# A change to a kernel

A Trainium2 kernel in Tile. Each change is traced through the code before it is run; then its result is given, and at the end why.

## The inputs

From the reference program:

~~~python
D_MODEL = 1024
BATCH = 1
SEQ = 1024
DEPTH = 1
N_BRANCHES = 4
BRANCH_WIDTH = 512
RMS_EPS = 1e-6
S5_GROUP = 16
S5_GROUPS = BRANCH_WIDTH // S5_GROUP
S5_STATE = 64
S5_DT_MIN = 1e-3
S5_DT_MAX = 1e-1
POOL_WINDOWS = (2, 4, 8, 16)
POOL_GROUP = BRANCH_WIDTH // len(POOL_WINDOWS)
SCONV_WIDTH = 3
MLSTM_HEADS = 4
MLSTM_HEAD_DIM = BRANCH_WIDTH // MLSTM_HEADS
MLSTM_CONV_WIDTH = 4
MLSTM_CHUNK = 64
MLSTM_F_BIAS_LO = 3.0
MLSTM_F_BIAS_HI = 6.0
IN_SIZES = (BRANCH_WIDTH, BRANCH_WIDTH,
            BRANCH_WIDTH, BRANCH_WIDTH,
            BRANCH_WIDTH, BRANCH_WIDTH, BRANCH_WIDTH, BRANCH_WIDTH,
            2 * BRANCH_WIDTH, BRANCH_WIDTH, BRANCH_WIDTH, MLSTM_HEADS, MLSTM_HEADS, BRANCH_WIDTH,
            N_BRANCHES * D_MODEL)
N_IN = sum(IN_SIZES)
kernel_name = 'hybrid_s5_pool_sconv_mlstm_gated_parallel'
_first_inputs = setup_inputs
_narrow_inputs = setup_inputs
~~~

The reference program's inputs, by name, type and shape:

~~~text
x: float32 [1, 1024, 1024]
norm_pre_w: float32 [1, 1024]
norm_post_w: float32 [1, 1024]
w_in: float32 [1, 1024, 10760]
s5_A_re: float32 [1, 32, 64]
s5_A_im: float32 [1, 32, 64]
s5_log_dt: float32 [1, 32]
s5_B_re: float32 [1, 32, 64, 16]
s5_B_im: float32 [1, 32, 64, 16]
s5_C_re: float32 [1, 32, 16, 64]
s5_C_im: float32 [1, 32, 16, 64]
s5_D: float32 [1, 512]
s5_w_glu: float32 [1, 512, 512]
pool_w: float32 [1, 4, 128, 128]
pool_scale: float32 [1, 512]
sconv_w: float32 [1, 3, 512]
mlstm_conv_w: float32 [1, 4, 1024]
mlstm_b_i: float32 [1, 4]
mlstm_b_f: float32 [1, 4]
mlstm_norm_w: float32 [1, 512]
w_branch: float32 [1, 4, 512, 1024]
w_out: float32 [1, 1024, 1024]
~~~

## The kernel

This version passes the check below. Parts that the changes do not touch are left out, as marked.

~~~python
import math
from contextlib import ExitStack
import concourse.bass as bass
import concourse.tile as tile
from concourse import mybir
from concourse._compat import with_exitstack
from concourse.masks import make_identity
F32 = mybir.dt.float32
F32R = mybir.dt.float32r
I32 = mybir.dt.int32
AF = mybir.ActivationFunctionType
ALU = mybir.AluOpType
PSUM = bass.MemoryType.PSUM
DRAM = bass.MemoryType.DRAM
P = 128
T = 1024
D = 1024
W = 512
HALF = 512
EPS = 1e-6
C_S5U, C_S5Z, C_PU, C_PZ = 0, 512, 1024, 1536
C_SX, C_SB, C_SC, C_SZ = 2048, 2560, 3072, 3584
C_QK, C_V, C_O, C_IF, C_MZ, C_G = 4096, 5120, 5632, 6144, 6152, 6664
AHEAD = 100
WARM = 14
GATES = tuple((b, d) for b in (3, 0, 1, 2) for d in (0, 2, 4, 6))
EARLY = ((0,), (1,), (2,), (3, 4))
ORDER = (3, 0, 1, 2)
PACE = 2
ML_TICKS = 3
DMA_SCRATCH = 1024
CFG = {"wr": 4, "w": 8, "ws": 3, "u": 3, "g": 12, "m": 4, "mm": 5, "sd": 3, "g2": 17}
MAGIC = 12582912.0
LOG2E = 1.4426950408889634
LN2_HI = 0.693359375
LN2_LO = -2.12194440e-4
TWO_PI = 2.0 * math.pi
# ... lines 38 to 40 left out
ATANH = [1.0 / (2 * k + 1) for k in range(9)]
class Kern:
    def __init__(self, ctx, tc, io):
        self.ctx, self.tc, self.nc, self.io = ctx, tc, tc.nc, io
        self.n = 0
    def nm(self, s):
        self.n += 1
        return f"{s}_{self.n}"
    def setup(self):
        tc, nc, ctx = self.tc, self.nc, self.ctx
        pool = lambda name, bufs=1, **kw: ctx.enter_context(tc.tile_pool(name=name, bufs=bufs, **kw))
        self.const = pool("const")
        self.bp = pool("blk", 14)
        self.wp = Tags(pool("wp"), CFG)
        self.gp = Tags(pool("gp"), CFG)
        self.mmp = pool("mm", CFG["mm"], space=PSUM)
        self.sdp = pool("sd", CFG["sd"], space=PSUM)
        self.dr = pool("dr", 1, space=DRAM)
        self.g2 = None
        self.sides = []
        self.ident = self.const.tile([P, P], F32, name="ident")
        make_identity(nc, self.ident)
        self.tri = self.const.tile([P, P], F32, name="tri")
        nc.gpsimd.memset(self.tri, 1.0)
        nc.gpsimd.affine_select(out=self.tri, in_=self.tri, pattern=[[1, P]], compare_op=ALU.is_ge,
                                fill=0.0, base=0, channel_multiplier=-1)
        warm = self.const.tile([P, 1], F32, name="warm")
        nc.vector.memset(warm, 1.0)
        nc.scalar.activation(out=warm, in_=warm, func=AF.Sqrt)
        d = lambda name, shape: self.dr.tile(shape, F32, name=name)
# ... lines 71 to 76 left out
    def blk(self, shape, dt, name):
        return self.bp.tile(shape, dt, tag="blk", name=self.nm(name))
    def slot(self, name, shape=(P, HALF), dt=F32, two=False):
        if two:
            return self.g2.tile(list(shape), dt, tag="g2", name=self.nm(name))
        return self.gp.tile(list(shape), dt, tag="g", name=self.nm(name))
    def stage(self, name, shape=(P, HALF)):
        return self.gp.tile(list(shape), F32, tag="m", name=self.nm(name))
    def u(self, name, shape=(P, HALF)):
        return self.wp.tile(list(shape), F32, tag="u", name=self.nm(name))
    def bank(self, name, shape=(P, HALF)):
        return self.mmp.tile(list(shape), F32, tag="mm", name=self.nm(name))
    def side(self, shape, name):
        return self.sdp.tile(shape, F32, tag="sd", name=self.nm(name))
    def tick(self, n=1):
        for _ in range(n):
            self.sides = [g for g in self.sides if next(g, self) is not self]
    def drain(self):
        while self.sides:
            self.tick()
    def ahead(self):
        return self.tc.high_priority(AHEAD)
    def split(self, src, hi, lo, hi_eng="act", lo_eng="pool"):
        nc = self.nc
        if hi_eng == "act":
            nc.scalar.activation(out=hi, in_=src, func=AF.Copy)
        else:
            nc.vector.tensor_copy(out=hi, in_=src)
        eng = nc.gpsimd if lo_eng == "pool" else nc.vector
        eng.tensor_tensor(out=lo, in0=src, in1=hi.bitcast(F32), op=ALU.subtract)
    def wsplit(self, src, kt=4):
        hi = self.wp.tile([P, kt, P], F32R, tag="w", name=self.nm("whi"))
        lo = self.wp.tile([P, kt, P], F32R, tag="w", name=self.nm("wlo"))
        self.split(src, hi, lo)
        return hi, lo
    def wraw(self, src, kt=4):
        raw = self.wp.tile([P, kt, P], F32, tag="wr", name=self.nm("raw"))
        self.nc.sync.dma_start(out=raw, in_=src.rearrange("(k p) c -> p k c", p=P))
        return raw
    def wload(self, src, kt=4):
        return self.wsplit(self.wraw(src, kt), kt)
    def mm3(self, out, w, x, kt=4, more=False):
        n, last = 0, 3 * kt - 1
        for a, b in ((w[0], x[0]), (w[0], x[1]), (w[1], x[0])):
            for k in range(kt):
                self.nc.tensor.matmul(out=out, lhsT=a(k), rhs=b(k), start=(n == 0 and not more), stop=(n == last),
                                      skip_group_check=more)
                n += 1
    @staticmethod
    def ks(pair):
        return tuple((lambda k, t=t: t[:, k, :]) for t in pair)
    def strassen(self, c1, c2, dest, func=AF.Copy, left=None, right=None):
        nc = self.nc
        w = self.io["w_in"][0] if left is None else left
        B = right or self.B
        tt = nc.vector.tensor_tensor
        raw = {}
        with self.ahead():
            for k in (1, 2):
                for i, c in ((1, c1), (2, c2)):
                    raw[i, k] = self.wraw(w[(k - 1) * HALF:k * HALF, c:c + P])
        def prod(src, key, name, ps=None):
            with self.ahead():
                wt = self.wsplit(src)
            more = ps is not None
            if not more:
                ps = self.bank(name)
            self.mm3(ps, self.ks(wt), self.ks(B[key]), more=more)
            self.tick()
            return ps
        def put(i, hf, ps, other=None, op=ALU.add):
            with self.ahead():
                out, view = dest(i, hf)
                if other is None:
                    nc.scalar.activation(out=out, in_=view(ps), func=func)
                    return
                a, b = (other, ps) if op == ALU.subtract else (ps, other)
                tt(out=out, in0=view(a), in1=view(b), op=op)
                if func != AF.Copy:
                    nc.scalar.activation(out=out, in_=out, func=func)
        def add(name, a, b):
            with self.ahead():
                t = self.u(name)
                tt(out=t, in0=a, in1=b, op=ALU.add)
            return t
        def s_tile(name, a, b, op):
            with self.ahead():
                t = self.wp.tile([P, 4, P], F32, tag="ws", name=self.nm(name))
                tt(out=t, in0=a, in1=b, op=op)
            return t
        pa = prod(raw[1, 1], "11", "p1")
        with self.ahead():
            p1 = self.u("p1")
            nc.scalar.activation(out=p1, in_=pa, func=AF.Copy)
        s3 = s_tile("s3", raw[1, 1], raw[2, 1], ALU.subtract)
        pc = prod(s3, "t3", "p7")
        s1 = s_tile("s1", raw[2, 1], raw[2, 2], ALU.add)
        s2 = s_tile("s2", s1, raw[1, 1], ALU.subtract)
        u2 = add("u2", prod(s2, "t2", "p6"), p1)
        u3 = add("u3", pc, u2)
        prod(raw[1, 2], "21", "p2", pa)
        put(0, 0, pa)
        pe = prod(s1, "t1", "p5")
        put(1, 1, pe, u3)
        s4 = s_tile("s4", raw[1, 2], s2, ALU.subtract)
        put(1, 0, prod(raw[2, 2], "t4", "p4"), u3, ALU.subtract)
        prod(s4, "22", "p3", pe)
        put(0, 1, pe, u2)
    def rstd(self, pool, ssq, n, inv, tag):
        nc = self.nc
        v = pool.tile([P, n], F32, tag=tag + "v", name=self.nm("rv"))
        r = pool.tile([P, n], F32, tag=tag + "r", name=self.nm("rr"))
        t = pool.tile([P, n], F32, tag=tag + "t", name=self.nm("rt"))
# ... lines 190 to 192 left out
        if n == 1:
            nc.vector.scalar_tensor_tensor(out=t, in0=r, scalar=v, in1=r, op0=ALU.mult, op1=ALU.mult)
        else:
            nc.vector.tensor_tensor(out=t, in0=r, in1=r, op=ALU.mult)
            nc.vector.tensor_tensor(out=t, in0=t, in1=v, op=ALU.mult)
# ... lines 198 to 200 left out
    def phase0(self):
        nc, io = self.nc, self.io
        x, wpre = io["x"], io["norm_pre_w"]
        names = ("11", "12", "21", "22")
        self.B = {n: (self.blk([P, 4, HALF], F32R, "bh" + n), self.blk([P, 4, HALF], F32R, "bl" + n)) for n in names}
        self.wv, self.wo = [], []
        wb = self.blk([P, D], F32, "wpre")
        self.warm_up()
        xs = {}
        def load(t, parts):
            xs[t] = self.blk([P, 2, D], F32, "x")
            n = D // parts
            for i in range(parts):
                nc.sync.dma_start(out=xs[t][:, 0, i * n:(i + 1) * n], in_=x[0, t * P:(t + 1) * P, i * n:(i + 1) * n])
        E = mybir.EngineType
        with self.tc.manual_schedule(engines={E.SP, E.Activation, E.DVE, E.Pool}):
            load(0, 2)
            nc.sync.dma_start(out=wb, in_=wpre.partition_broadcast(P))
            raw = [self.wp.tile([P, HALF], F32, tag="wr" if k < 4 else "ws", name=self.nm("raw")) if k < 7 else self.stage("raw")
                   for k in range(8)]
            hl = []
            for k in range(8):
                two = k < 6
                hl.append((self.slot("o2h", dt=F32R, two=two), self.slot("o2l", dt=F32R, two=two)))
            self.wv = hl
            def fetch(k):
                nc.sync.dma_start(out=raw[k], in_=io["w_in"][0, k * P:(k + 1) * P, C_V:C_V + HALF])
            def hi(k):
                nc.scalar.activation(out=hl[k][0], in_=raw[k], func=AF.Copy)
            def lo(k, eng):
                eng.tensor_tensor(out=hl[k][1], in0=raw[k], in1=hl[k][0].bitcast(F32), op=ALU.subtract)
            ve, po = nc.vector, nc.gpsimd
            for k in range(4):
                fetch(k)
            load(1, 1)
            for k in range(4, 8):
                fetch(k)
            self.norm(0, xs[0], wb)
            for k in range(3):
                hi(k)
# ... lines 241 to 245 left out
            lo(3, ve)
            self.norm(1, xs[1], wb)
            for k in range(4, 8):
                hi(k)
                lo(k, po if k % 2 == 0 else ve)
            self.turn(1, xs[1])
        for t in range(2, 8):
# ... lines 253 to 255 left out
    def warm_up(self):
        nc = self.nc
        z = self.u("z")
        nc.vector.memset(z, 0.0)
        ps = self.bank("warm")
        for _ in range(WARM):
            nc.tensor.matmul(out=ps, lhsT=z[:, 0:P].bitcast(mybir.dt.bfloat16)[:, 0:P], rhs=z.bitcast(mybir.dt.bfloat16)[:, 0:HALF], start=True, stop=True)
    def norm(self, t, xh, wb):
        nc = self.nc
        xt, hn = xh[:, 0, :], xh[:, 1, :]
        ssq = self.const.tile([P, 1], F32, name=self.nm("ssq"))
        if t == 0:
            sq = self.const.tile([P, 2], F32, name="ssq2")
# ... lines 269 to 278 left out
    def turn(self, t, xh):
        nc = self.nc
        hn = xh[:, 1, :]
        for kk in range(2):
            ps = self.side([P, 4, P], "tp")
            for k in range(4):
                c = (kk * 4 + k) * P
                nc.tensor.transpose(out=ps[:, k, :], in_=hn[:, c:c + P], identity=self.ident)
            bh, bl = self.B[f"{kk + 1}{t // 4 + 1}"]
            s = slice((t % 4) * P, (t % 4 + 1) * P)
            nc.scalar.activation(out=bh[:, :, s], in_=ps, func=AF.Copy)
            nc.vector.tensor_tensor(out=bl[:, :, s], in0=ps, in1=bh[:, :, s].bitcast(F32), op=ALU.subtract)
    def wload_o2(self, c0, k, alloc):
        nc = self.nc
        raw = self.wp.tile([P, HALF], F32, tag="wr", name=self.nm("raw"))
        nc.sync.dma_start(out=raw, in_=self.io["w_in"][0, k * P:(k + 1) * P, c0:c0 + HALF])
        hi, lo = alloc("o2h"), alloc("o2l")
        self.split(raw, hi, lo)
        return hi, lo
    def proj_o2(self, ws, t):
        ps = self.bank("o2")
        s = slice((t % 4) * P, (t % 4 + 1) * P)
        hh, hl = ((lambda k, i=i: self.B[f"{k // 4 + 1}{t // 4 + 1}"][i][:, k % 4, s]) for i in range(2))
        n = 0
        for k0 in (0, 4):
            for a, wi in ((hh, 0), (hl, 0), (hh, 1)):
                for k in range(k0, k0 + 4):
                    self.nc.tensor.matmul(out=ps, lhsT=a(k), rhs=ws[k][wi], start=(n == 0), stop=(n == 23))
                    n += 1
        return ps
    def combos(self):
        nc = self.nc
        B = self.B
# ... lines 312 to 317 left out
        for k in range(4):
# ... lines 319 to 332 left out
            for key, t in (("t2", t2), ("t3", t3), ("t1", t1)):
                self.split(t, B[key][0][:, k, :], B[key][1][:, k, :], lo_eng="dve" if key == "t2" else "pool")
            full[k] = t2
        return full
    def combos_last(self, full):
        nc, B = self.nc, self.B
        del B["12"]
        B["t4"] = (self.blk([P, 4, HALF], F32R, "bht4"), self.blk([P, 4, HALF], F32R, "blt4"))
        f = lambda key, i, k: B[key][i][:, k, :].bitcast(F32)
        for k in range(4):
            t = full[k]
            nc.vector.tensor_tensor(out=t, in0=t, in1=f("21", 0, k), op=ALU.subtract)
            nc.vector.tensor_tensor(out=t, in0=t, in1=f("21", 1, k), op=ALU.subtract)
            self.split(t, B["t4"][0][:, k, :], B["t4"][1][:, k, :], lo_eng="dve")
    def load_vectors(self):
        nc, io = self.nc, self.io
        rows = self.const.tile([52, P], F32, name="vrows")
        nc.sync.dma_start(out=rows[0:32, :], in_=io["mlstm_conv_w"][0].rearrange("k (t c) -> (k t) c", c=P))
        nc.sync.dma_start(out=rows[32:44, :], in_=io["sconv_w"][0].rearrange("k (t c) -> (k t) c", c=P))
        nc.sync.dma_start(out=rows[44:48, :], in_=io["pool_scale"][0].rearrange("(t c) -> t c", c=P))
        nc.sync.dma_start(out=rows[48:52, :], in_=io["mlstm_norm_w"][0].rearrange("(t c) -> t c", c=P))
        ps = self.side([P, 512], "vps")
        nc.tensor.transpose(out=ps[:, 0:52], in_=rows, identity=self.ident[0:52, 0:52])
        self.vec = self.const.tile([P, 52], F32, name="vec")
        nc.vector.tensor_copy(out=self.vec, in_=ps[:, 0:52])
    def if_weights(self):
        nc = self.nc
        raw = self.u("ifraw", (P, 8, 8))
        nc.sync.dma_start(out=raw, in_=self.io["w_in"][0, :, C_IF:C_IF + 8].rearrange("(k p) c -> p k c", p=P))
        self.wif = []
        for kk in range(2):
            w = self.wp.tile([P, 4, P], F32R, tag="w", name=f"wif{kk}")
            r = raw[:, kk * 4:kk * 4 + 4, :]
            nc.gpsimd.memset(w.bitcast(F32), 0.0)
            nc.vector.tensor_copy(out=w[:, :, 0:8], in_=r)
            nc.vector.tensor_tensor(out=w[:, :, 8:16], in0=r, in1=w[:, :, 0:8].bitcast(F32), op=ALU.subtract)
            self.wif.append(w)
    def if_proj(self):
        nc = self.nc
        self.ifsb = []
        for hf in range(2):
            ps = self.bank("ifp")
            n = 0
            for i in range(2):
                for k in range(8):
                    nc.tensor.matmul(out=ps, lhsT=self.wif[k // 4][:, k % 4, :], rhs=self.B[f"{k // 4 + 1}{hf + 1}"][i][:, k % 4, :],
                                     start=(n == 0), stop=(n == 15))
                    n += 1
            sb = self.u("ifsb", (16, HALF))
            nc.scalar.activation(out=sb, in_=ps[0:16, :], func=AF.Copy)
            self.ifsb.append(sb)
    def mlstm_gates(self):
        nc, io = self.nc, self.io
        ct = lambda shape, name: self.const.tile(shape, F32, name=name)
        tp = self.side([P, 8, 16], "iftp")
        for c in range(8):
            nc.tensor.transpose(out=tp[:, c, :], in_=self.ifsb[c // 4][:, (c % 4) * P:(c % 4 + 1) * P], identity=self.ident[0:16, 0:16])
        ifs = self.u("ifs", (P, 8, 16))
        nc.vector.tensor_copy(out=ifs, in_=tp)
        bias = ct([P, 8], "ifb")
        nc.sync.dma_start(out=bias[:, 0:4], in_=io["mlstm_b_i"].partition_broadcast(P))
        nc.sync.dma_start(out=bias[:, 4:8], in_=io["mlstm_b_f"].partition_broadcast(P))
        gt = ct([P, 8, 8], "gt")
        nc.vector.tensor_tensor(out=gt, in0=ifs[:, :, 0:8], in1=ifs[:, :, 8:16], op=ALU.add)
        nc.vector.tensor_tensor(out=gt, in0=gt, in1=bias.unsqueeze(1).to_broadcast([P, 8, 8]), op=ALU.add)
        gi, gf = gt[:, :, 0:4], gt[:, :, 4:8]
        na, e, z, z2, q, lf = (ct([P, 8, 4], n) for n in ("na", "le", "lz", "lz2", "lq", "lf"))
        nc.vector.scalar_tensor_tensor(out=na, in0=gf, scalar=-1.0, in1=gf, op0=ALU.mult, op1=ALU.min)
        nc.scalar.activation(out=e, in_=na, func=AF.Exp)
# ... lines 402 to 430 left out
        sm = self.const.tile([4, 16], F32, name="sm")
        nc.vector.memset(sm, 0.0)
        self.mrow, self.srow = (self.dr.tile([4, T], F32, name=n) for n in ("mrow", "srow"))
        smscr = self.dr.tile([4, 16], F32, name="smscr")
        last = lambda t, a, b: cv(t)[:, a:b, P - 1:P]
        prev = None
        for hf in range(2):
# ... lines 438 to 441 left out
            M = self.slot("Mrow", (4, HALF))
# ... lines 443 to 460 left out
        for c in range(8):
            nc.tensor.transpose(out=mps[:, c, :], in_=rows["M", c // 4][:, (c % 4) * P:(c % 4 + 1) * P], identity=self.ident[0:4, 0:4])
        self.enm = ct([P, 8, 4], "enm")
        nc.vector.tensor_tensor(out=self.enm, in0=mps, in1=bt, op=ALU.add)
        nc.scalar.activation(out=self.enm, in_=self.enm, func=AF.Exp, scale=-1.0)
        nc.sync.dma_start(out=smscr, in_=sm)
        smb = ct([P, 4, 16], "smb")
        nc.sync.dma_start(out=smb, in_=smscr.partition_broadcast(P))
        self.dec = ct([P, 4, 8], "dec")
        nc.vector.tensor_tensor(out=self.dec, in0=smb[:, :, 0:8], in1=smb[:, :, 8:16], op=ALU.subtract)
        nc.scalar.activation(out=self.dec, in_=self.dec, func=AF.Exp)
        self.ws = ct([P, 8, 4], "wst")
        nc.vector.tensor_tensor(out=self.ws, in0=self.ap, in1=smb[:, :, 8:16].rearrange("p h c -> p c h"), op=ALU.subtract)
        nc.scalar.activation(out=self.ws, in_=self.ws, func=AF.Exp)
    def qk_pair(self, h):
        nc = self.nc
        xc = {(i, hf): None for i in range(2) for hf in range(2)}
        def dest(i, hf):
            xc[i, hf] = self.slot("xc", (P, HALF + 3), two=True)
            return xc[i, hf][:, 3:HALF + 3], lambda t: t
        self.strassen(C_QK + h * P, C_QK + W + h * P, dest)
        out = []
        for i in range(2):
            ct = i * 4 + h
            w = lambda k: self.vec[:, k * 8 + ct:k * 8 + ct + 1]
            nc.gpsimd.memset(xc[i, 0][:, 0:3], 0.0)
            nc.vector.tensor_copy(out=xc[i, 1][:, 0:3], in_=xc[i, 0][:, HALF:HALF + 3])
            res = []
            for hf in range(2):
                x = xc[i, hf]
                acc = self.slot("cacc", two=True)
                nc.scalar.activation(out=acc, in_=x[:, 0:HALF], func=AF.Copy, scale=w(0))
                for k in range(1, 4):
                    nc.vector.scalar_tensor_tensor(out=acc, in0=x[:, k:k + HALF], scalar=w(k), in1=acc, op0=ALU.mult, op1=ALU.add)
                sg = x[:, 0:HALF]
                nc.scalar.activation(out=sg, in_=acc, func=AF.Sigmoid)
                nc.gpsimd.tensor_tensor(out=acc, in0=acc, in1=sg, op=ALU.mult)
                res.append(acc)
            out.append(res)
        return out
    def mlstm_head(self, h, qT, kT):
        nc = self.nc
        sc = float(P) ** -0.5
        cols = slice(h * P, (h + 1) * P)
        st = {}
        def prep(hf):
            hs_ = slice(hf * HALF, (hf + 1) * HALF)
            cs = slice(hf * 4, hf * 4 + 4)
            E = self.slot("E", (P, 4, P))
            nc.sync.dma_start(out=E.rearrange("p c t -> p (c t)"), in_=self.mrow[h:h + 1, hs_].partition_broadcast(P))
            v1 = self.slot("v", (P, 4, P + 1), two=True)
            nc.sync.dma_start(out=v1[:, :, 0:P], in_=self.vscr[hs_, cols].rearrange("(c p) e -> p c e", p=P))
            nc.gpsimd.memset(v1[:, :, P:P + 1], 1.0)
            qs = self.slot("qs")
            nc.sync.dma_start(out=qs, in_=self.srow[h:h + 1, hs_].partition_broadcast(P))
            nc.gpsimd.tensor_tensor(out=E, in0=self.ap[:, cs, h:h + 1].to_broadcast([P, 4, P]), in1=E, op=ALU.subtract)
            nc.gpsimd.affine_select(out=E, in_=E, pattern=[[0, 4], [1, P]], compare_op=ALU.is_ge, fill=-1e30,
                                    base=0, channel_multiplier=-1)
            nc.scalar.activation(out=E, in_=E, func=AF.Exp)
            st[hf] = dict(E=E, v1=v1, qs=qs, cs=cs, hs_=hs_)
        def scores(hf):
            d = st[hf]
            kp = self.side([P, 4, P], "kp")
            sp = self.side([P, 4, P], "sp")
            for c in range(4):
                s = slice(c * P, (c + 1) * P)
                nc.tensor.transpose(out=kp[:, c, :], in_=kT[hf][:, s], identity=self.ident)
            for c in range(4):
                s = slice(c * P, (c + 1) * P)
                nc.tensor.matmul(out=sp[:, c, :], lhsT=kT[hf][:, s], rhs=qT[hf][:, s], start=True, stop=True)
            d["kw"] = self.slot("kw", (P, 4, P))
            nc.vector.tensor_tensor(out=d["kw"], in0=kp, in1=self.ws[:, d["cs"], h:h + 1].to_broadcast([P, 4, P]), op=ALU.mult)
            nc.vector.scalar_tensor_tensor(out=d["E"], in0=sp, scalar=sc, in1=d["E"], op0=ALU.mult, op1=ALU.mult)
            nc.gpsimd.tensor_tensor(out=d["qs"], in0=qT[hf], in1=d["qs"], op=ALU.mult)
        def states(hf):
            d = st[hf]
            d["C"] = self.slot("Cs", (P, 4, P + 1))
            for c2 in range(2):
                cp = self.side([P, 2, 256], "cp")
                n = 1 if (hf and c2) else 2
                for cc in range(n):
                    cl = c2 * 2 + cc
                    nc.tensor.matmul(out=cp[:, cc, 0:P + 1], lhsT=d["kw"][:, cl, :], rhs=d["v1"][:, cl, :], start=True, stop=True)
                for cc in range(n):
                    c = hf * 4 + c2 * 2 + cc
                    o = d["C"][:, c2 * 2 + cc, :]
                    if c == 0:
                        nc.vector.tensor_copy(out=o, in_=cp[:, cc, 0:P + 1])
                    else:
                        nc.vector.scalar_tensor_tensor(out=o, in0=st["C", c], scalar=self.dec[:, h, c:c + 1], in1=cp[:, cc, 0:P + 1],
                                                       op0=ALU.mult, op1=ALU.add)
                    st["C", c + 1] = o
        def outputs(hf, c2):
            d = st[hf]
            if c2 == 0:
                d["hs"] = self.slot("hs", (P, 4, P), two=True)
                d["o"] = self.slot("o", (P, 4, P), two=True)
                nc.sync.dma_start(out=d["o"], in_=self.oscr[d["hs_"], cols].rearrange("(c p) e -> p c e", p=P))
                d["ssq"] = self.const.tile([P, 4], F32, tag="mssq", bufs=2, name=self.nm("mssq"))
                d["den"] = self.const.tile([P, 4], F32, tag="den", bufs=2, name=self.nm("den"))
            hs, o, ssq, den = d["hs"], d["o"], d["ssq"], d["den"]
            npz = self.side([P, 2, 256], "np")
            for cc in range(2):
                cl = c2 * 2 + cc
                c = hf * 4 + cl
                ov = npz[:, cc, 0:P + 1]
                nc.tensor.matmul(out=ov, lhsT=d["E"][:, cl, :], rhs=d["v1"][:, cl, :], start=True, stop=(c == 0))
                if c > 0:
                    nc.tensor.matmul(out=ov, lhsT=d["qs"][:, cl * P:(cl + 1) * P], rhs=st["C", c], start=False, stop=True)
            dv = den[:, c2 * 2:c2 * 2 + 2]
            d0 = hf * 4 + c2 * 2
            nc.vector.tensor_copy(out=dv.unsqueeze(2), in_=npz[:, :, P:P + 1])
            nc.vector.scalar_tensor_tensor(out=dv, in0=dv, scalar=-1.0, in1=dv, op0=ALU.mult, op1=ALU.max)
            nc.vector.tensor_tensor(out=dv.unsqueeze(2), in0=dv.unsqueeze(2), in1=self.enm[:, d0:d0 + 2, h:h + 1], op=ALU.max)
            nc.vector.reciprocal(out=dv, in_=dv)
            for cc in range(2):
                cl = c2 * 2 + cc
                nc.vector.scalar_tensor_tensor(out=hs[:, cl, :], in0=npz[:, cc, 0:P], scalar=den[:, cl:cl + 1],
                                               in1=o[:, cl, :], op0=ALU.mult, op1=ALU.mult)
                jk = self.const.tile([P, P], F32, tag="jk", bufs=1, name=self.nm("jk"))
                nc.scalar.activation(out=jk, in_=hs[:, cl, :], func=AF.Square, accum_out=ssq[:, cl:cl + 1])
            if c2:
                r = self.rstd(self.const, ssq, 4, 1.0 / P, f"ml{hf}")
                nc.gpsimd.tensor_tensor(out=hs, in0=hs, in1=r.unsqueeze(2).to_broadcast([P, 4, P]), op=ALU.mult)
        def store(hf):
            d = st[hf]
            tp = self.side([P, 4, P], "htp")
            for c in range(4):
                nc.tensor.transpose(out=tp[:, c, :], in_=d["hs"][:, c, :], identity=self.ident)
            y = self.stage("yd")
            nc.scalar.activation(out=y, in_=tp.rearrange("p c t -> p (c t)"), func=AF.Copy, scale=self.vec[:, 48 + h:49 + h])
            nc.sync.dma_start(out=self.yscr[3][cols, d["hs_"]], in_=y)
        prep(0)
        for _ in range(ML_TICKS):
            yield
        scores(0)
        prep(1)
        yield
        states(0)
        yield
        outputs(0, 0)
        yield
        outputs(0, 1)
        scores(1)
# ... lines 605 to 614 left out
    def sconv_xc(self, i):
        nc = self.nc
        t = {}
        def dest(j, hf):
            t[j, hf] = self.slot("sx" if j == 0 else "sc", (P, HALF + 2) if j == 0 else (P, HALF))
            return (t[j, hf][:, 2:HALF + 2] if j == 0 else t[j, hf]), lambda a: a
        self.strassen(C_SX + i * P, C_SC + i * P, dest)
        w = lambda k: self.vec[:, 32 + k * 4 + i:33 + k * 4 + i]
        nc.gpsimd.memset(t[0, 0][:, 0:2], 0.0)
        for hf in range(2):
            x = t[0, hf]
            nc.vector.tensor_tensor(out=x[:, 2:HALF + 2], in0=x[:, 2:HALF + 2], in1=t[1, hf], op=ALU.mult)
        nc.vector.tensor_copy(out=t[0, 1][:, 0:2], in_=t[0, 0][:, HALF:HALF + 2])
        for hf in range(2):
# ... lines 629 to 632 left out
        return t[1, 0], t[1, 1]
    def sconv_bz(self, i, acc):
        nc = self.nc
        t = {}
        def dest(j, hf):
            t[j, hf] = self.slot("sb")
            return t[j, hf], lambda a: a
        self.strassen(C_SB + i * P, C_SZ + i * P, dest)
        for hf in range(2):
# ... lines 642 to 647 left out
    def pool_uz(self, i):
        nc = self.nc
        t = {}
        def dest(j, hf):
            t[j, hf] = self.slot("pu", (P, HALF + 16)) if j == 0 else self.slot("pz")
            return (t[j, hf][:, 16:HALF + 16] if j == 0 else t[j, hf]), lambda a: a
        self.strassen(C_PU + i * P, C_PZ + i * P, dest)
        self.sides.append(self.pool_chain(i, t))
    def pool_chain(self, i, t):
# ... lines 657 to 663 left out
        for hf in range(2):
# ... lines 665 to 672 left out
            if hf == 0:
                hd = self.const.tile([P, 16], F32, tag="phd", name=self.nm("phd"))
# ... lines 675 to 693 left out
    def s5_u(self, i):
        t = {}
        def dest(j, hf):
            t[j, hf] = self.slot("s5u")
            v = lambda a: a.rearrange("p (c t) -> p c t", t=8)
            return t[j, hf].rearrange("p (t c) -> p c t", t=8), v
        self.strassen(C_S5U + i * P, C_S5U + (i + 1) * P, dest)
        for (j, hf), u in t.items():
            self.nc.sync.dma_start(out=self.us5[hf, (i + j) * P:(i + j + 1) * P, :], in_=u)
    def s5_exp(self, pool, x, name, want_m1):
        nc = self.nc
        tl = lambda s: pool.tile([P, 16], F32, tag="e", name=name + s)
        xc, k, r, p, s2, ok = (tl(s) for s in ("xc", "k", "r", "p", "s2", "ok"))
        ki = pool.tile([P, 16], I32, tag="e", name=name + "ki")
# ... lines 708 to 721 left out
        ex = pool.tile([P, 16], F32, name=name + "ex")
# ... lines 723 to 726 left out
        em = pool.tile([P, 16], F32, name=name + "em")
        stt(out=em, in0=s2, scalar=-1.0, in1=p, op0=ALU.add, op1=ALU.add)
        return ex, em
    def cmul(self, eng, orr, oi, ar, ai, br, bi, t):
        tt = eng.tensor_tensor
        tt(out=orr, in0=ar, in1=br, op=ALU.mult)
        tt(out=t, in0=ai, in1=bi, op=ALU.mult)
        tt(out=orr, in0=orr, in1=t, op=ALU.subtract)
        tt(out=oi, in0=ar, in1=bi, op=ALU.mult)
        tt(out=t, in0=ai, in1=br, op=ALU.mult)
        tt(out=oi, in0=oi, in1=t, op=ALU.add)
    def s5_gen(self, sp):
        nc, io = self.nc, self.io
        ts, tt, stt = nc.vector.tensor_scalar, nc.vector.tensor_tensor, nc.vector.scalar_tensor_tensor
        tl = lambda name, shape=(P, 16), dt=F32: sp.tile(list(shape), dt, name="s5" + name)
        te = lambda name: sp.tile([P, 16], F32, tag="e", name="s5" + name)
        prow = sp.tile([16, 3, P], F32, tag="m2", name="s5prow")
# ... lines 744 to 748 left out
        Br, Bi = (sp.tile([P, 16, 16], F32, tag="m2", name="s5" + n) for n in ("Br", "Bi"))
# ... lines 750 to 752 left out
        for nm_, dst in (("s5_C_re", Cr), ("s5_C_im", Ci)):
            cin = sp.tile([P, 4, 2, 64], F32, tag="m2", name=self.nm("cin"))
# ... lines 755 to 767 left out
        for gp in range(2):
            nc.sync.dma_start(out=drow[:, gp, :, 0:16], in_=io["s5_D"][0].rearrange("(b j g p) -> g b j p", j=2, g=2, p=16)[gp])
        dps = self.side([64, 2, 8], "dps")
        for gp in range(2):
# ... lines 772 to 777 left out
        for gp in range(2):
# ... lines 779 to 786 left out
        dt, _ = self.s5_exp(sp, ldt2, "e1", False)
# ... lines 788 to 805 left out
        pwr, pwi = (sp.tile([P, 16, 9], F32, tag="m2", name="s5" + n) for n in ("pwr", "pwi"))
# ... lines 807 to 832 left out
        bt = sp.tile([P, 16, 16], F32, tag="s2", name="s5bt")
        b16 = lambda t: t.unsqueeze(2).to_broadcast([P, 16, 16])
        self.cmul(nc.vector, bbr, bbi, Br, Bi, b16(lr), b16(li), bt)
        pt = sp.tile([P, 16, 4], F32, tag="s1", name="s5pt")
# ... lines 837 to 858 left out
        ci = sp.tile([P, 24], I32, tag="s1", name="s5ci")
        nc.gpsimd.iota(ci[:, 0:8], pattern=[[1, 8]], base=0, channel_multiplier=0)
        nc.gpsimd.iota(ci[:, 8:24], pattern=[[8, 16]], base=0, channel_multiplier=0)
        cf = sp.tile([P, 24], F32, tag="s1", name="s5cf")
        nc.vector.tensor_copy(out=cf, in_=ci)
        ph, p2 = (sp.tile([P, 16, 24], F32, tag="m2", name="s5" + n) for n in ("ph", "p2"))
# ... lines 865 to 880 left out
        J = 2
        usv = [self.us5[hf].rearrange("(g p) (t c) -> (p t) g c", p=16, t=8) for hf in range(2)]
        ysv = self.ys5.rearrange("(g p) (t c) -> g t p c", p=16, t=8)
        s1 = lambda name: sp.tile([P, J, P], F32, tag="s1", name=self.nm(name))
        s2 = lambda name: sp.tile([P, 2, J, P], F32, tag="s2", name=self.nm(name))
        def inputs(b):
            V = sp.tile([P, 2 * J, P], F32, tag="m2", name=self.nm("V"))
            for hf in range(2):
                nc.sync.dma_start(out=V[:, :, hf * 64:hf * 64 + 64], in_=usv[hf][:, b * 2 * J:(b + 1) * 2 * J, :])
            return V
        def in_map(b):
            j = slice(b * J, b * J + J)
            wr, wi, wt = s1("wr"), s1("wi"), s1("wt")
            v4 = lambda t: t.rearrange("q j (p t) -> q j p t", t=8)
            pw = lambda t: t[:, j, 1:9].unsqueeze(2).to_broadcast([P, J, 16, 8])
            bb = lambda t: t[:, j, :].unsqueeze(3).to_broadcast([P, J, 16, 8])
            self.cmul(nc.vector, v4(wr), v4(wi), pw(rvr), pw(rvi), bb(bbr), bb(bbi), v4(wt))
            return wr, wi
        def out_map(b):
            j = slice(b * J, b * J + J)
            car = sp.tile([P, J, 9, 16], F32, tag="car", name=self.nm("car"))
            cai = sp.tile([P, J, 9, 16], F32, tag="cai", name=self.nm("cai"))
            cat = sp.tile([P, J, 9, 16], F32, tag="s2", name=self.nm("cat"))
# ... lines 904 to 913 left out
        V, (wr, wi), (car, cai) = inputs(0), in_map(0), out_map(0)
        for b in range(16 // J):
# ... lines 916 to 921 left out
            Wb = sp.tile([P, J, 2, P], F32, tag="m2", name=self.nm("Wb"))
# ... lines 923 to 925 left out
            Tt = sp.tile([P, 2 * J, P], F32, tag="m2", name=self.nm("T"))
# ... lines 927 to 953 left out
            U, Z = s2("U"), s2("Z")
# ... lines 955 to 964 left out
            X = U
# ... lines 966 to 984 left out
            Y = sp.tile([P, 2 * J, P], F32, tag="m2", name=self.nm("Y"))
# ... lines 986 to 993 left out
    def s5_glu(self):
        nc, io = self.nc, self.io
        for hf in range(2):
# ... lines 997 to 1008 left out
            for m in range(4):
# ... lines 1010 to 1022 left out
                yield
    def put_yz(self, yz, key, src, two):
        hi, lo = self.slot("yzh", dt=F32R, two=two), self.slot("yzl", dt=F32R, two=two)
        self.split(src, hi, lo, lo_eng="dve")
        yz[key] = (hi, lo)
    def load_y(self, bi, i, hf):
        y = self.stage("y")
        self.ld = self.nc.sync.dma_start(out=y, in_=self.yscr[bi][i * P:(i + 1) * P, hf * HALF:(hf + 1) * HALF])
        return y
    def load_yz(self, bi, yz):
        for hf in range(2):
            for i in range(4):
                self.put_yz(yz, (i, hf), self.load_y(bi, i, hf), hf == 1 or bi != ORDER[-1])
# ... lines 1036 to 1038 left out
        def dest(j, hf):
            t[j, hf] = self.slot("z")
            return t[j, hf], lambda a: a
        self.strassen(c0 + i * P, c0 + (i + 1) * P, dest)
        for (j, hf), z in t.items():
# ... lines 1044 to 1050 left out
    def gates(self, bi, d):
        t = {}
        def dest(j, hf):
            t[j, hf] = self.slot("sg")
            return t[j, hf], lambda a: a
        c = C_G + bi * D + d * P
        self.strassen(c, c + P, dest, AF.Sigmoid)
        return t
    def part(self, scr, i, hf):
        return scr[i * P:(i + 1) * P, hf * HALF:(hf + 1) * HALF]
    def keep_gates(self, bi, d):
        for (j, hf), sg in self.gates(bi, d).items():
            self.nc.sync.dma_start(out=self.part(self.gscr[bi], d + j, hf), in_=sg)
    def merge(self, w, yz, bi, d, hf):
        nc = self.nc
        sg = self.slot("sg")
# ... lines 1067 to 1083 left out
    def branch_w(self, bi, d):
        with self.ahead():
            return self.wload(self.io["w_branch"][0, bi, :, d * P:(d + 1) * P])
# ... lines 1087 to 1105 left out
    def out_operands(self):
        nc, w = self.nc, self.io["w_out"]
        self.C = {}
        for kk in range(2):
            for nh in range(2):
                hi, lo = self.C[kk, nh] = tuple(self.blk([P, 4, HALF], F32R, n) for n in ("woh", "wol"))
                for k in range(4):
                    t = self.wp.tile([P, HALF], F32, tag="ws", name=self.nm("wo"))
# ... lines 1114 to 1118 left out
    def final_vectors(self):
        nc, io = self.nc, self.io
        self.pw = []
        for nh in range(2):
            t = self.slot("pw", two=True)
            with self.tc.issue_after(self.ld.ins):
                nc.sync.dma_start(out=t, in_=io["norm_post_w"][:, nh * HALF:(nh + 1) * HALF].partition_broadcast(P))
            self.pw.append(t)
    def final(self, t):
# ... lines 1128 to 1137 left out
        ssq = self.const.tile([P, 2], F32, tag="fssq", bufs=2, name=self.nm("fssq"))
        for nh in range(2):
# ... lines 1140 to 1143 left out
            with self.ahead():
                c.append(self.slot("c"))
                nc.vector.tensor_tensor(out=c[nh], in0=ps, in1=self.pw[nh], op=ALU.mult)
                jk = self.stage("jk")
                nc.scalar.activation(out=jk, in_=ps, func=AF.Square, accum_out=ssq[:, nh:nh + 1])
            self.tick()
        with self.ahead():
            nc.vector.tensor_tensor(out=ssq[:, 0:1], in0=ssq[:, 0:1], in1=ssq[:, 1:2], op=ALU.add)
            r = self.rstd(self.const, ssq[:, 0:1], 1, 1.0 / D, f"p0{t % 2}")
        for nh in range(2):
            nc.vector.scalar_tensor_tensor(out=c[nh], in0=c[nh], scalar=r, in1=x[nh], op0=ALU.mult, op1=ALU.add)
            nc.sync.dma_start(out=io["out"][0, rows, nh * HALF:(nh + 1) * HALF], in_=c[nh])
    def run(self):
        nc, tc = self.nc, self.tc
        self.setup()
        with tc.tile_pool(name="g2a", bufs=CFG["g2"]) as self.g2:
            self.phase0()
            self.load_vectors()
            rc = self.const.tile([P, 16], F32, name="rcnt")
            rci = self.const.tile([P, 16], I32, name="rcnti")
            nc.gpsimd.iota(rci, pattern=[[1, 16]], base=1, channel_multiplier=0)
            nc.vector.tensor_copy(out=rc, in_=rci)
            nc.vector.reciprocal(out=rc, in_=rc)
            self.rcnt = rc
            self.if_weights()
            for t in range(8):
                ps = self.proj_o2(self.wv, t)
                st = self.u("vst")
                nc.vector.tensor_copy(out=st, in_=ps)
                nc.sync.dma_start(out=self.vscr[t * P:(t + 1) * P, :], in_=st)
            self.if_proj()
            def alloc(n):
                if len(self.wo) < 4:
                    return self.wp.tile([P, HALF], F32R, tag="w", name=self.nm(n))
                return self.slot(n, dt=F32R)
            for k in range(8):
                self.wo.append(self.wload_o2(C_O, k, alloc))
            full = self.combos()
            for t in range(8):
                ps = self.proj_o2(self.wo, t)
                st = self.u("ost")
                nc.scalar.activation(out=st, in_=ps, func=AF.Sigmoid)
                nc.sync.dma_start(out=self.oscr[t * P:(t + 1) * P, :], in_=st)
                if t == 0:
                    self.sides.append(self.mlstm_gates())
                self.tick()
            self.combos_last(full)
            between = (lambda: self.s5_u(0), lambda: self.s5_u(2), lambda: None, lambda: None)
            for h in range(4):
                qT, kT = self.qk_pair(h)
                self.sides.append(self.mlstm_head(h, qT, kT))
                between[h]()
                for n in EARLY[h]:
                    self.keep_gates(*GATES[n])
            self.drain()
        with tc.tile_pool(name="sp", bufs=1) as sp0:
            s5 = self.s5_gen(Tags(sp0, S5_BUFS))
            self.sides.append(s5)
            for n in range(EARLY[-1][-1] + 1, len(GATES)):
                self.keep_gates(*GATES[n])
            while any(g is s5 for g in self.sides):
                self.tick()
        with tc.tile_pool(name="g2b", bufs=CFG["g2"]) as self.g2:
            for i in (0, 2):
                self.gate_path(0, C_S5Z, i)
            self.sides.append(self.s5_glu())
            for i in (0, 2):
                self.gate_path(3, C_MZ, i)
            self.drain()
            self.ready |= {0, 3}
            merges = self.merges()
            self.sides.append(merges)
            for i in range(4):
                self.pool_uz(i)
# ... lines 1218 to 1231 left out
class Tags:
    def __init__(self, pool, bufs):
        self.pool, self.bufs = pool, bufs
    def tile(self, shape, dt, name, tag=None):
        if tag is None:
            return self.pool.tile(shape, dt, name=name)
        return self.pool.tile(shape, dt, tag=tag, bufs=self.bufs[tag], name=name)
# ... lines 1239 to 1241 left out
def kernel_body(ctx: ExitStack, tc: tile.TileContext, **io):
    Kern(ctx, tc, io).run()
_INS = ['x', 'norm_pre_w', 'norm_post_w', 'w_in', 's5_A_re', 's5_A_im', 's5_log_dt', 's5_B_re', 's5_B_im',
        's5_C_re', 's5_C_im', 's5_D', 's5_w_glu', 'pool_w', 'pool_scale', 'sconv_w', 'mlstm_conv_w',
        'mlstm_b_i', 'mlstm_b_f', 'mlstm_norm_w', 'w_branch', 'w_out']
def build(nc, shapes):
    import numpy as _np
    io = {}
    for name in _INS:
        shape, dtype = shapes[name]
        io[name] = nc.dram_tensor(f"in_{name}_dram", shape, mybir.dt.from_np(_np.dtype(dtype)), kind="ExternalInput").ap()
    io["out"] = nc.dram_tensor("out_0_dram", (1, T, D), F32, kind="ExternalOutput").ap()
    with tile.TileContext(nc, schedule_with_timeline_sim=True) as tc:
        kernel_body(tc, **io)
def kernel(**inputs):
    import numpy as _np
    import concourse.bacc as _bacc
    from concourse.bass_utils import run_bass_kernel_spmd as _run
    nc = _bacc.Bacc("TRN2", target_bir_lowering=False, num_devices=1, dynamic_dma_scratch_size=DMA_SCRATCH)
    arrays = {f"in_{n}_dram": _np.ascontiguousarray(inputs[n]) for n in _INS}
    build(nc, {n: (inputs[n].shape, inputs[n].dtype) for n in _INS})
    r = _run(nc, [arrays], core_ids=[0])
    return r.results[0]["out_0_dram"]
~~~

## The check

Each version is built for the chip and then run in the instruction-level simulator with its race detector on. The run must end, and the outputs must be finite and agree with the reference within bounds. A version can fail by a data race, a semaphore race, a deadlock, NaN or inf, wrong values, a read of memory that it has not written, or a refusal by the build. The simulator fills memory that was never written with NaN and refuses most reads of bytes that still belong to an earlier tile. Tile gives a tile its slot at its first write; tiles of one tag take their slots in the order in which the code first writes them, while other ready work may be reordered; a deadlock over slots is found when the kernel is built. The race detector takes semaphore waits and drains, with what follows from them, as order. Queue order serves between TensorE's matmuls and transposes, except in the row-tile case below; on another engine it does not order a compute instruction's write after an earlier compute instruction's read, whatever the distance. It also counts as data races, when nothing orders them, two engines on one PSUM bank and 32-partition quadrant, reads included; two matmuls from different row tiles of one tiling mode into one bank and quadrant; and two Pool instructions in which different Q7 cores both read or both write the same 16 partitions, the cores being counted from each operand's start partition. A wait on an engine's compute instruction covers its earlier compute instructions. Most reads of SBUF or PSUM bytes last written under another tensor's name are refused, padding included.

## Change 1, to the kernel above

~~~diff
--- before.py
+++ after.py
@@ -27,7 +27,6 @@
 EARLY = ((0,), (1,), (2,), (3, 4))
 ORDER = (3, 0, 1, 2)
 PACE = 2
-ML_TICKS = 3
 DMA_SCRATCH = 1024
 CFG = {"wr": 4, "w": 8, "ws": 3, "u": 3, "g": 12, "m": 4, "mm": 5, "sd": 3, "g2": 17}
 MAGIC = 12582912.0
@@ -479,30 +478,35 @@
             xc[i, hf] = self.slot("xc", (P, HALF + 3), two=True)
             return xc[i, hf][:, 3:HALF + 3], lambda t: t
         self.strassen(C_QK + h * P, C_QK + W + h * P, dest)
-        out = []
         for i in range(2):
-            ct = i * 4 + h
-            w = lambda k: self.vec[:, k * 8 + ct:k * 8 + ct + 1]
             nc.gpsimd.memset(xc[i, 0][:, 0:3], 0.0)
             nc.vector.tensor_copy(out=xc[i, 1][:, 0:3], in_=xc[i, 0][:, HALF:HALF + 3])
-            res = []
-            for hf in range(2):
-                x = xc[i, hf]
-                acc = self.slot("cacc", two=True)
-                nc.scalar.activation(out=acc, in_=x[:, 0:HALF], func=AF.Copy, scale=w(0))
-                for k in range(1, 4):
-                    nc.vector.scalar_tensor_tensor(out=acc, in0=x[:, k:k + HALF], scalar=w(k), in1=acc, op0=ALU.mult, op1=ALU.add)
-                sg = x[:, 0:HALF]
-                nc.scalar.activation(out=sg, in_=acc, func=AF.Sigmoid)
-                nc.gpsimd.tensor_tensor(out=acc, in0=acc, in1=sg, op=ALU.mult)
-                res.append(acc)
-            out.append(res)
-        return out
-    def mlstm_head(self, h, qT, kT):
+        return xc
+    def qk_conv(self, h, xc, out, i, hf):
+        nc = self.nc
+        ct = i * 4 + h
+        w = lambda k: self.vec[:, k * 8 + ct:k * 8 + ct + 1]
+        x = xc[i, hf]
+        acc = out[i][hf] = self.slot("cacc", two=True)
+        nc.scalar.activation(out=acc, in_=x[:, 0:HALF], func=AF.Copy, scale=w(0))
+        for k in range(1, 4):
+            nc.vector.scalar_tensor_tensor(out=acc, in0=x[:, k:k + HALF], scalar=w(k), in1=acc, op0=ALU.mult, op1=ALU.add)
+        yield
+        sg = x[:, 0:HALF]
+        nc.scalar.activation(out=sg, in_=acc, func=AF.Sigmoid)
+        nc.gpsimd.tensor_tensor(out=acc, in0=acc, in1=sg, op=ALU.mult)
+    def mlstm_head(self, h, xc):
         nc = self.nc
         sc = float(P) ** -0.5
         cols = slice(h * P, (h + 1) * P)
         st = {}
+        qT, kT = out = {}, {}
+        def conv(hf):
+            pair = [self.qk_conv(h, xc, out, i, hf) for i in range(2)]
+            while pair:
+                pair = [g for g in pair if next(g, self) is not self]
+                if pair:
+                    yield
         def prep(hf):
             hs_ = slice(hf * HALF, (hf + 1) * HALF)
             cs = slice(hf * 4, hf * 4 + 4)
@@ -591,11 +595,11 @@
             nc.scalar.activation(out=y, in_=tp.rearrange("p c t -> p (c t)"), func=AF.Copy, scale=self.vec[:, 48 + h:49 + h])
             nc.sync.dma_start(out=self.yscr[3][cols, d["hs_"]], in_=y)
         prep(0)
-        for _ in range(ML_TICKS):
-            yield
+        yield from conv(0)
+        yield
         scores(0)
         prep(1)
-        yield
+        yield from conv(1)
         states(0)
         yield
         outputs(0, 0)
@@ -1190,8 +1194,7 @@
             self.combos_last(full)
             between = (lambda: self.s5_u(0), lambda: self.s5_u(2), lambda: None, lambda: None)
             for h in range(4):
-                qT, kT = self.qk_pair(h)
-                self.sides.append(self.mlstm_head(h, qT, kT))
+                self.sides.append(self.mlstm_head(h, self.qk_pair(h)))
                 between[h]()
                 for n in EARLY[h]:
                     self.keep_gates(*GATES[n])
~~~

### Trace

1. The diff, hunk by hunk.
   - Constants: `ML_TICKS = 3` goes; no memory.
   - `qk_pair`: keeps the Strassen product, the 3-column halo memset and halo copy on four `xc` tiles (tag g2, `[128, 515]`), and returns the dict.
   - `qk_conv`: a new generator for one (i, hf), with one `cacc` tile (g2), ScalarE, VectorE and Pool work, and one `yield`.
   - `mlstm_head`: takes `xc`; `qT, kT = out = {}, {}`; new `conv(hf)`.
   - Schedule: `prep(0)`, `conv(0)`, one yield, `scores(0)`, `prep(1)`, `conv(1)`, `states(0)`.
   - `run`: the head is built from `self.qk_pair(h)`.
   - No tag count, pool, PSUM bank or semaphore is changed.

2. Names. Does the chained assignment give the right containers? The right side is one tuple of two dicts. It is unpacked into `qT, kT` and also bound to `out`, so `out[0] is qT` and `out[1] is kT`. `acc = out[i][hf] = self.slot("cacc", two=True)` stores query tiles for i=0 and key tiles for i=1, as the list form did. `qT[hf]` and `kT[hf]` work the same on dicts. `w` is created inside each generator frame with its own `ct = i * 4 + h`, so an interleaved partner cannot change it. For h=2, i=1, ct=6 and w(3) is column 30, inside the 32 convolution columns of `self.vec`. No printed line still uses `ML_TICKS`.

3. Generator mechanics. `next(g, self) is not self` keeps a generator that yields None and drops one that has ended. In `conv(0)`, pass 1 issues both accumulations; both yield, `pair` has two members, and `conv` yields. Pass 2 issues sigmoid and product for both; both end, `pair` is empty, no yield follows and the loop ends. Each conv therefore costs one tick. `scores(0)` comes two ticks after `prep(0)` instead of three. Between `scores(0)` and `states(0)` there is still one tick.

4. Are `qT[hf]` and `kT[hf]` complete before their readers? `scores(0)` follows a finished `conv(0)` and reads `kT[0]`, `qT[0]`. `scores(1)` is reached after `outputs(0, 1)`, after `conv(1)`, which filled `[1]`. Each `acc` is fully written by the first activation, `out=acc, in_=x[:, 0:HALF]`, then rewritten in place. Tile derives the waits from ScalarE to VectorE to ScalarE to Pool to TensorE from those accesses. Lines 605 to 614 are left out, but they sit after this point.

5. Halo bytes. Does the deferred convolution read unwritten or altered columns? Taps read x columns 0 to 514. `dest` gives 3 to 514 to the `put` calls, and all four of (0,0), (1,1), (1,0), (0,1) are written. Columns 0 to 2 come from the memset for hf=0 and from `xc[i, 0][:, HALF:HALF + 3]` for hf=1, both traced inside `qk_pair`, before the head starts. The sigmoid of half 0 later overwrites columns 0 to 511 of `xc[i, 0]`; the halo source is 512 to 514 and was copied earlier. Within one half, sigmoid into x comes after tap 3 of the same x, and the write after read is across engines on a tile that Tile tracks. Closed.

6. g2 slots, 17. Is too much alive at once? In code order for head 0: four `xc` (4); `v` of half 0 (5); two `cacc` (7); after pass 2, `xc[0,0]` and `xc[1,0]` have had their last use (5); `v` of half 1 (6); two `cacc` (8); then `xc[*,1]` end and the half 0 `cacc` tiles have ended at `scores(0)` (4). `outputs(0, 0)` adds `hs` and `o` (6). Even if a whole head's largest set of about 8 overlapped the next pair's four `xc`, that gives 12. Holding half 1 of `xc` longer is offset by `cacc` being allocated per half. The twelve `hl` tiles in g2 end with `proj_o2(self.wv, t)`, before `combos`.

7. Can an overlap of three heads arise? A head is appended after its pair. Each Strassen has seven `prod` calls, each with a tick. For h=0 and h=1, `s5_u` and one gate give 14 ticks, then the next pair 7; for h=2, 7 plus 7; for h=3, 14 and then `drain()`. The printed yields up to `outputs(0, 1)` are conv 1, plain 1, conv 1, after states 1, after outputs 1, so five. The rest is left out and unchanged. The head is one tick shorter than before, so its tail ends no later against the neighbours.

8. g slots, 12. Does a shift by one tick crowd `E`, `qs`, `kw`, `Cs` against the four `s5u` or `sg`? `prep(0)` holds 2. After `scores(0)` and `prep(1)`: `E`, `qs`, `kw`, `E`, `qs` = 5. `states(0)` adds `Cs` = 6, and `kw` of half 0 ends. `scores(1)` comes after `E` and `qs` of half 0 end: `Cs`, `E`, `qs`, `kw` = 4, and a second `Cs` makes 5. Six plus four destination tiles is 10, at or below 12. The eight output-gate operands in g end in `proj_o2(self.wo, 7)`. With first writes in code order and live sets that fit, the earliest unissued instruction always finds slots whose releases lie behind it, so no cycle closes.

9. PSUM. `sd` has three banks. `scores` opens `kp` and `sp`; `states` uses `cp`, `outputs` `np`, each read in the same stretch. The conv steps use no bank, so their interleaving with `mm` accumulations such as `pa` and `pe` adds no PSUM access. The `u` tag, with three slots for p1, u2, u3, gains no user.

10. Is `self.ws` there for the earlier `scores(0)` of head 0? `mlstm_gates` is appended at t=0 of the output-gate loop, gets eight ticks there and seven in `qk_pair(0)`, 15 before the head exists, and stands ahead of the head in `sides`. Its yields are in left-out lines, so the count is not fixed. `prep(0)` keeps its tick and already needs `self.ap`. `self.ws` is set in the final printed stretch, with no yield shown after the last transposes. A shortfall would need the gates to end exactly on the one lost tick after at least 17; the printed body, a loop of two halves, does not suggest that.

11. Legality and races. The operands are the same as before: VectorE `scalar_tensor_tensor` with a `[128, 1]` scalar, ScalarE Copy and Sigmoid, Pool product on SBUF only. The Trainium skill's GPSIMD page says a Pool instruction reading partitions that another core wrote needs a wait; both inputs and the output start at partition 0, so each core keeps its own 16. Neighbouring Pool work, the affine select and memset of `prep`, also starts at 0.

12. Pool lifetime. Do the half 1 tiles outlive g2a? `self.drain()` inside the `with` ticks until every side has ended, so `conv(1)` of head 3 and its readers are traced before the pool closes.

13. Weighing. No fault was met. The riskiest new access is `conv(1)` reading `xc[i, 1]` several ticks after its product; it is closed by the halo copy kept in `qk_pair` and by the g2 count of at most about 12 of 17. The residual risk is slot timing in left-out lines. A pass is forecast.

Verdict before the run: it passes the check (chance of passing: 88 in 100).

### Result

The version produced NaN or inf.

~~~text
NonfiniteError: yscr3_91 has 65536 nan elements, 100%
~~~

## Trying a fix

`yscr3_91` is likely the scratch `self.yscr[3]`; 65536 is 128 x 512, one block of 128 channels by one half, and 100% NaN means that block was never written. Only `store` in `mlstm_head` is shown writing it. Python looks up `self.sides.append` before it evaluates the argument. In the new `self.sides.append(self.mlstm_head(h, self.qk_pair(h)))`, the append is thus bound to the old list; `qk_pair` then runs `strassen`, whose seven `self.tick()` calls each rebind `self.sides` to a new list. The head is appended to the abandoned list, and no tick or `drain()` ever runs it. A repair can finish `qk_pair` before the lookup, as the old `qT, kT` line did. The other printed appends only create generators or append a ready one.

~~~diff
--- before.py
+++ after.py
@@ -1195,5 +1195,6 @@
             between = (lambda: self.s5_u(0), lambda: self.s5_u(2), lambda: None, lambda: None)
             for h in range(4):
-                self.sides.append(self.mlstm_head(h, self.qk_pair(h)))
+                xc = self.qk_pair(h)
+                self.sides.append(self.mlstm_head(h, xc))
                 between[h]()
                 for n in EARLY[h]:
~~~

With the pair computed first, the append reaches the list that later ticks and `drain()` use, so all four heads run and `store` writes the scratch. The heads now execute for the first time since the change, so a slot or ordering fault could still surface. Counted generously, g2 needs 16 of 17 slots and g about 10 of 12; `self.ws` is likely ready. A pass is expected, with left-out lines as the remaining risk. Chance of passing: 88 in 100.

The patched version passed the check.

The run confirms that heads placed in the live list write finite values within bounds, with no reported race or slot deadlock; the patched version was not run on a chip. The patch cures the fault and adds no order between instructions. It gives up only the nested call, and the deferred convolutions stay. The two guesses marked "likely", on the scratch's name and on `self.ws`, rested on left-out lines.

## Why change 1 failed

The rule is Python's evaluation order: the bound method `self.sides.append` is fixed before its argument is evaluated. It decides the case only because the printed `tick` assigns a new list instead of editing the old one, and does so even when the list is empty.

Before the change, `qT, kT = self.qk_pair(h)` was its own statement, so the last rebinding came before the lookup. A chip would be harmed too: the failing program holds no mLSTM head instructions, so branch 3 would be formed from stale DRAM (not run).

The trace in hindsight. Step 7 went wrong: "A head is appended after its pair" holds for the call itself, but the list is looked up before the pair, so the ticks that step 7 counts for the head never reach it. Step 1 recorded that the head "is built from `self.qk_pair(h)`", but no step asked which list receives it. Step 12 repeated the assumption: "`self.drain()` inside the `with` ticks until every side has ended" is true only of generators still in `self.sides`. Step 10 did so too: the gates generator "stands ahead of the head in `sides`", while no head was in the live list.

What steps 3 to 12 say of the timing, slots and order of the head and its convolutions describes instructions that the failing version did not issue; the halo memset and copy of step 5 are in `qk_pair` and were issued. In the patched version those instructions are issued, and the check passes. In step 13, "No fault was met" falls.

The printed code sufficed: the diff moves a call that reaches `tick` into the argument of an append, and the body of `tick` is printed. Step 7 even counted the seven ticks of each Strassen product, which do the replacing.

To carry over. When a change nests a call in the arguments of a method reached through an attribute, as in `obj.list.append(...)`, check whether that call rebinds the attribute. For each generator that issues instructions, confirm it is in the list that is later ticked or drained, or is run to its end in another way, as `qk_conv` is by `next` and `conv` by `yield from`.
